# A change to a kernel

A Trainium2 kernel in Tile. Each change is traced through the code before it is run; then its result is given, and at the end why.

## The inputs

From the reference program:

~~~python
D_MODEL = 1024
BATCH = 1
SEQ = 256
DEPTH = 2
HEAD_DIM = 64
ROPE_DIM = HEAD_DIM // 4
ROPE_THETA = 500000.0
NORM_EPS = 1e-6
NEG_INF = -1e30
FORCE_SCORE = 1e6
MOBA_HEADS = D_MODEL // (2 * HEAD_DIM)
MOBA_BLOCK = 256
MOBA_TOPK = 3
MOBA_QCHUNK = 32
DIFF_HEADS = D_MODEL // (4 * HEAD_DIM)
DIFF_VDIM = 2 * HEAD_DIM
DIFF_QCHUNK = 128
MOBA_W = MOBA_HEADS * HEAD_DIM
DIFF_QK_W = DIFF_HEADS * 2 * HEAD_DIM
DIFF_V_W = DIFF_HEADS * DIFF_VDIM
EVEN_IN = 3 * MOBA_W + 2 * DIFF_QK_W + DIFF_V_W
EVEN_MIX = MOBA_W + DIFF_V_W
NSA_HEADS = D_MODEL // HEAD_DIM
NSA_GROUP = 4
NSA_KV_HEADS = NSA_HEADS // NSA_GROUP
CMP_BLOCK = 32
CMP_STRIDE = 16
CMP_HIDDEN = 256
SLC_BLOCK = 64
SLC_TOPN = 16
WINDOW = 512
NSA_QCHUNK = 16
NSA_Q_W = NSA_HEADS * HEAD_DIM
NSA_KV_W = NSA_KV_HEADS * HEAD_DIM
ODD_IN = NSA_Q_W + 6 * NSA_KV_W + 3 * NSA_HEADS
ODD_MIX = NSA_Q_W
MOE_GROUPS = 4
MOE_PER_GROUP = 4
MOE_EXPERTS = MOE_GROUPS * MOE_PER_GROUP
MOE_TOPK = 2
MOE_FF = 256
DEPTH_2 = 1
def setup_inputs(seed=0):
    out = dict(first_inputs(seed))
    for name, value in second_inputs(seed + 1).items():
        if name != "x":
            out[name + "_2"] = value
    return out
def setup_inputs(seed=0):
    import zlib
    import numpy as np
    out = dict(_drawn_inputs(seed))
    spreads = {}
    factors = {'norm1_g': 8.0,
     'norm2_g': 3.541,
     'ev_lambda': 8.0,
     'ev_subln_g': 6.379,
     'od_cmp_pos': 5.244,
     'od_cmp_b1': 8.0,
     'od_cmp_b2': 27.39,
     'moe_bg': 6.619,
     'moe_be': 8.0,
     'b_mod_2': 3.979,
     'conv_b_2': 5.006,
     'd_skip_2': 5.72,
     'ssd_norm_w_2': 6.205,
     'forget_b_2': 25.776,
     'b_router_group_2': 18.442,
     'b_router_expert_2': 56.318,
     'ln2_b_2': 2.822}
    for name, (base, spread) in spreads.items():
        noise = np.random.default_rng([zlib.crc32(name.encode()), seed]).standard_normal(out[name].shape)
        drawn = base * np.exp(spread * noise) if base else spread * noise
        out[name] = jnp.asarray(drawn.astype(out[name].dtype))
    for name, factor in factors.items():
        out[name] = (out[name] * factor).astype(out[name].dtype)
    return out
~~~

## The kernel

This version passes the check below. Parts that the changes do not touch are left out, as marked.

~~~python
import math
from contextlib import ExitStack, contextmanager
import concourse.bass as bass
import concourse.tile as tile
from concourse import mybir
from concourse.masks import make_identity
from concourse._compat import with_exitstack
F32 = mybir.dt.float32
F32R = mybir.dt.float32r
BF16 = mybir.dt.bfloat16
I32 = mybir.dt.int32
AF = mybir.ActivationFunctionType
OP = mybir.AluOpType
AX = mybir.AxisListType
ET = mybir.EngineType
P = 128
D = 1024
NT = 2
KB = D // P
HD = 64
NE = 16
CAP = 64
NEG = -1e30
NORM_EPS = 1e-6
LN_EPS = 1e-5
ALPHA = 2.0 ** 0.25
LAMBDA_INIT = 0.8 - 0.6
MORE_MAX = NT * P * 2 // (CAP + 1)
EXTRA_AT = 8
MIX_CAP = (10, 22, 34)
MOE_AT = (14, 27, 36)
LATER_AT = 12
GN = 4
NRING = 9
NLATE = 4
LATE_END = 4
GELU_C = math.sqrt(2.0 / math.pi)
@with_exitstack
def transformer_kernel(ctx: ExitStack, tc: tile.TileContext, A, out, stages=None):
    nc = tc.nc
    PE, ACT, DVE, POOL = nc.tensor, nc.scalar, nc.vector, nc.gpsimd
    def on(s):
        return stages is None or s in stages
    cp = ctx.enter_context(tc.tile_pool(name="cp", bufs=1))
    ring = ctx.enter_context(tc.tile_pool(name="ring", bufs=NRING))
    keep = ctx.enter_context(tc.tile_pool(name="keep", bufs=1))
    ps = ctx.enter_context(tc.tile_pool(name="ps", bufs=1, space=bass.MemoryType.PSUM))
    class Phase:
        pool = None
        def tile(self, *a, **k):
            return self.pool.tile(*a, **k)
    wk = Phase()
    @contextmanager
    def phase(name):
        with tc.tile_pool(name=name, bufs=1) as p:
            wk.pool = p
            yield
            wk.pool = None
    def f32(ap):
        return ap.bitcast(F32)
    def mm(o, l, r, start, stop):
        return PE.matmul(o, l, r, start=start, stop=stop, skip_group_check=True)
    def psA(name="pa"):
        return ps.tile([P, 512], F32, tag="pa", name=name, bufs=4)
    def psB(name="pb"):
        return ps.tile([P, 512], F32, tag="pb", name=name, bufs=4)
    def big(shape, dt=F32, name="big"):
        return keep.tile(shape, dt, tag="b8", name=name, bufs=5)
    def mid(shape, dt=F32, name="mid"):
        return wk.tile(shape, dt, tag="b4", name=name, bufs=NMID[0])
    def sml(shape, dt=F32, name="sml"):
        return keep.tile(shape, dt, tag="s", name=name, bufs=6)
    def row(name="row"):
        return keep.tile([P, 512], F32, tag="row", name=name, bufs=3)
    def tiny(shape, dt=F32, name="tiny"):
        return keep.tile(shape, dt, tag="tiny", name=name, bufs=20)
    NMID, NPR = [4], [3]
    late = [0]
    def rtile(name):
        if late[0]:
            late[0] += 1
            if (late[0] - 2) % (NRING + NLATE) >= NRING:
                return wk.tile([P, 2048], F32, tag="w2", name=name, bufs=NLATE)
        return ring.tile([P, 2048], F32, tag="w", name=name)
    def wtile(src, a, b, name="w"):
        step = 2048 // b
        out = []
        for a0 in range(0, a, step):
            n = min(step, a - a0)
            v = rtile(name)[:, :n * b].rearrange("p (a b) -> p a b", b=b)
            nc.sync.dma_start(v, src[:, a0:a0 + n])
            out += [v[:, j] for j in range(n)]
        return out
    ident = cp.tile([P, P], F32, name="ident")
    make_identity(nc, ident)
    identb = cp.tile([P, P], BF16, name="identb")
# ... lines 97 to 99 left out
    maskq = cp.tile([P, P], BF16, name="maskq")
    DVE.tensor_scalar(maskq, diff, 0.0, NEG, op0=OP.is_gt, op1=OP.mult)
    maskt = cp.tile([P, P], BF16, name="maskt")
    DVE.tensor_scalar(maskt, diff, 0.0, NEG, op0=OP.is_lt, op1=OP.mult)
    uinc = cp.tile([P, P], F32, name="uinc")
    DVE.tensor_scalar(uinc, diff, 0.0, None, op0=OP.is_ge)
    ustr = cp.tile([P, P], BF16, name="ustr")
    DVE.tensor_scalar(ustr, diff, 0.0, None, op0=OP.is_gt)
    ones = cp.tile([P, P], F32, name="ones")
    DVE.memset(ones, 1.0)
    mhalf = cp.tile([P, 1], F32, name="mhalf")
    DVE.memset(mhalf, -0.5)
    onesb = cp.tile([P, P], BF16, name="onesb")
    DVE.memset(onesb, 1.0)
    iota_c = cp.tile([P, CAP], F32, name="iota_c")
    POOL.iota(iota_c, pattern=[[1, CAP]], base=0, channel_multiplier=0, allow_small_or_imprecise_dtypes=True)
    iota_e = cp.tile([P, NE], F32, name="iota_e")
    POOL.iota(iota_e, pattern=[[1, NE]], base=0, channel_multiplier=0, allow_small_or_imprecise_dtypes=True)
    more = NT * P // CAP - 1
    iota_x = cp.tile([P, NE, more], F32, name="iota_x")
    POOL.iota(iota_x, pattern=[[-more, NE], [-1, more]], base=NE * more, channel_multiplier=0,
              allow_small_or_imprecise_dtypes=True)
    thr = cp.tile([P, NE, more], F32, name="thr")
    POOL.iota(thr, pattern=[[0, NE], [CAP, more]], base=CAP, channel_multiplier=0,
              allow_small_or_imprecise_dtypes=True)
    rank4 = cp.tile([P, 4], F32, name="rank4")
    POOL.iota(rank4, pattern=[[-1, 4]], base=4, channel_multiplier=0, allow_small_or_imprecise_dtypes=True)
    x = cp.tile([P, NT, D], F32, name="x")
    cT = {}
    def load_c(key, q):
        r = tiny([P, KB], name="craw" + key)
        q.dma_start(r, A[key].rearrange("o (p kb) -> p (o kb)", kb=KB))
        th = tiny([P, KB], name="cth" + key)
        ACT.activation(th, r, AF.Tanh, scale=0.5)
        DVE.scalar_tensor_tensor(th, th, 1.0, r, op0=OP.add, op1=OP.mult)
        t = cp.tile([P, KB, 32], F32, name="ct" + key)
        POOL.memset(t, 0.0)
        DVE.tensor_scalar(t[:, :, 0], th, 0.5, None, op0=OP.mult)
        cT[key] = t
    load_c("c", nc.sync)
    bcol = cp.tile([P, 3, 6, KB], F32, name="bcol")
    gcol = cp.tile([P, 2, 2, KB], F32, name="gcol")
    brow = cp.tile([48, P], F32, name="brow")
    DVE.memset(brow, 0.0)
    def load_bias(l, q):
        b = A["ada_b"][l] if l < 2 else A["b_mod_2"][0]
        q.dma_start(bcol[:, l], b.rearrange("(v p kb) -> p v kb", v=6, kb=KB))
        for a in range(2):
            q.dma_start(brow[16 * l + 8 * a:16 * l + 8 * a + 8],
                        b[(3 * a + 2) * D:(3 * a + 3) * D].rearrange("(j d) -> j d", d=P))
# ... lines 150 to 154 left out
    rope = cp.tile([P, NT, 2, 16], F32, name="rope")
    nc.scalar.dma_start(rope, A["rope"].rearrange("(t p) a b -> p t a b", p=P))
    prm = cp.tile([P, P], F32, name="prm")
    convw = cp.tile([P, 80], F32, name="convw")
    subln = cp.tile([P, 1], F32, name="subln")
    wr = cp.tile([P, 3, KB, 20], F32, name="wr")
    br = cp.tile([P, 3, 20], F32, name="br")
    def load_router(l):
        for c0, c1, w, b in ((0, 4, "moe_wg", "moe_bg"), (4, 20, "moe_we", "moe_be")) if l < 2 else \
                ((0, 4, "w_router_group_2", "b_router_group_2"), (4, 20, "w_router_expert_2", "b_router_expert_2")):
            i = l if l < 2 else 0
            nc.sync.dma_start(wr[:, l, :, c0:c1], A[w][i].rearrange("(p kb) n -> p kb n", kb=KB))
            nc.sync.dma_start(br[:, l, c0:c1], A[b][i].partition_broadcast(P))
    def load_mix0():
        nc.sync.dma_start(subln, A["ev_subln_g"].rearrange("o p -> p o"))
        load_router(0)
        load_bias(1, nc.sync)
    def load_rest():
        load_c("c_2", nc.sync)
        load_bias(2, nc.sync)
        load_router(1)
        load_router(2)
        prm_r = sml([P, P], name="prm_r")
        POOL.memset(prm_r, 0.0)
        nc.sync.dma_start(prm_r[0:64], A["conv_w_2"][0].rearrange("j (cb p) -> (j cb) p", p=P))
        nc.sync.dma_start(prm_r[64:80], A["conv_b_2"][0].rearrange("(cb p) -> cb p", p=P))
        nc.sync.dma_start(prm_r[80:88], A["ssd_norm_w_2"][0].rearrange("(cb p) -> cb p", p=P))
        nc.sync.dma_start(prm_r[88:120], A["od_cmp_pos"][0].rearrange("k (j h) d -> (k j) (h d)", h=2))
        nc.sync.dma_start(prm_r[121:122, 0:64], A["od_cmp_b2"][0, 0:1])
        nc.sync.dma_start(prm_r[121:122, 64:128], A["od_cmp_b2"][0, 0:1])
        pp = psB("pprm")
        PE.transpose(pp[:, :P], prm_r, ident)
        DVE.tensor_copy(prm, pp[:, :P])
        DVE.tensor_scalar(convw, prm[:, 0:80], 0.5, None, op0=OP.mult)
    tasks = []
    def ada_w(l):
        return A["ada_w"][l] if l < 2 else A["w_mod_2"][0]
    def gemv(l, v, hf):
        c0 = v * D + hf * 512
        wt = wtile(ada_w(l)[:, c0:c0 + 512].rearrange("(p kb) n -> p kb n", kb=KB), KB, 512, name="wada")
        acc = row("acc")
        c = cT["c" if l < 2 else "c_2"]
        if on_pe[0]:
            p = psB("pgemv")
            for k in range(2):
                for j in range(4):
                    mm(p[32 * j:32 * j + 32], c[:, 2 * j + k], wt[2 * j + k], k == 0, k == 1)
            ACT.activation(acc, p, AF.Copy)
        else:
            DVE.tensor_scalar(acc, wt[0], c[:, 0, 0:1], None, op0=OP.mult)
            for kb in range(1, KB):
                DVE.scalar_tensor_tensor(acc, wt[kb], c[:, kb, 0:1], acc, op0=OP.mult, op1=OP.add)
        return acc
    def mod_cols(l, v, name, finish):
        t = cp.tile([P, KB], F32, name="mc" + name)
        def half(hf):
            acc = gemv(l, v, hf).rearrange("q (p kb) -> q kb p", kb=KB)
            p = psB("pmod")
            s = slice(64 * hf, 64 * hf + 64)
            for kb in range(KB):
                mm(p[s, kb:kb + 1], acc[:, kb], ones[:, 0:1], True, True)
            finish(t[s], p[s, :KB], s)
        for hf in range(2):
            tasks.append(lambda hf=hf: half(hf))
        return t
    def mod_shift(l, v, name):
        return mod_cols(l, v, name, lambda o, p, s: DVE.tensor_add(o, p, bcol[s, l, v]))
    def mod_scale(l, v, i, name):
        def finish(o, p, s):
            DVE.scalar_tensor_tensor(o, p, 1.0, bcol[s, l, v], op0=OP.add, op1=OP.add)
            if l < 2:
                DVE.tensor_mul(o, o, gcol[s, i, l])
        return mod_cols(l, v, name, finish)
    def mod_gate(l, v, name, plus):
        out_ = {}
        def half(hf):
            if hf == 0:
                out_["g"] = keep.tile([P, D], F32, tag="gate", name="gate" + name, bufs=2)
            acc = gemv(l, v, hf)
            p = psB("pgate")
            s = slice(hf * 512, (hf + 1) * 512)
            r = 16 * l + 8 * ((v - 2) // 3) + 4 * hf
            mm(p, ones, acc, True, False)
            for j in range(4):
                mm(p[:, j * P:(j + 1) * P], ident[0:48, r + j:r + j + 1].to_broadcast([48, P]), brow, False, j == 3)
            ACT.activation(out_["g"][:, s], p, AF.Copy, bias=plus)
        for hf in range(2):
            tasks.append(lambda hf=hf: half(hf))
        return lambda: out_["g"]
    done = [0]
    cap = [36]
    on_pe = [True]
    def fill(n=1, pe=False):
        on_pe[0] = pe
        while n > 0 and tasks and done[0] < cap[0]:
            tasks.pop(0)()
            done[0] += 1
            n -= 1
    def fill_to(n):
        cap[0] = max(cap[0], n)
        fill(n - done[0], True)
    def pow_rstd(o, i, scale, eps):
        DVE.tensor_scalar(o, i, scale, eps, op0=OP.mult, op1=OP.add)
        POOL.tensor_tensor(o, o, mhalf[:, 0:1].to_broadcast(o.shape) if len(o.shape) == 2 else mhalf[:, 0:1, None].to_broadcast(o.shape),
                           op=OP.pow)
    def rms_stats(src):
        ss = tiny([P, NT, 2], name="ss")
        for hf in range(2):
            for t in range(NT):
                ACT.activation(row("junk"), src[:, t, hf * 512:(hf + 1) * 512], AF.Square,
                               accum_out=ss[:, t, hf:hf + 1])
        r = tiny([P, NT], name="rstd")
        DVE.tensor_add(r, ss[:, :, 0], ss[:, :, 1])
        pow_rstd(r, r, 1.0 / D, NORM_EPS)
        return r, None
    def ln_stats(src):
        mv = tiny([P, NT, 2], name="mv")
        st = [tiny([P, 2, 6], name="bn") for t in range(NT)]
        for hf in range(2):
            for t in range(NT):
                DVE.bn_stats(st[t][:, hf], src[:, t, hf * 512:(hf + 1) * 512])
        for t in range(NT):
            DVE.bn_aggr(mv[:, t], st[t])
        r = tiny([P, NT], name="rstd")
        pow_rstd(r, mv[:, :, 1], 1.0, LN_EPS)
        nb = tiny([P, NT], name="nb")
        DVE.scalar_tensor_tensor(nb, mv[:, :, 0], -1.0, r, op0=OP.mult, op1=OP.mult)
        return r, nb
    def stats(src, kind):
        return (rms_stats if kind == "rms" else ln_stats)(src)
    def normed(src, st):
        r, nb = st
        xn = big([P, NT, KB, P], name="xn")
        for t in range(NT):
# ... lines 289 to 299 left out
    def split_to(hi, lo, src, eng=None):
        ACT.activation(hi, src, AF.Copy)
        DVE.tensor_sub(lo, src, f32(hi))
    def transposed(xn, k2, ps_):
        p = ps_("ptr")
        for j in range(2):
            for t in range(NT):
                PE.transpose(p[:, j * 256 + t * P: j * 256 + (t + 1) * P], xn[:, t, 2 * k2 + j], ident)
        return p
# ... lines 309 to 327 left out
    def split_w(wv, n, name="ws"):
        hi = keep.tile([P, 512], F32R, tag="whi", name=name + "h", bufs=3)[:, :n]
        lo = keep.tile([P, 512], F32R, tag="wlo", name=name + "l", bufs=3)[:, :n]
        ACT.activation(hi, wv, AF.Copy)
        DVE.tensor_sub(lo, wv, f32(hi))
        return hi, lo
    def projA(h, src, n, kbs, k0=0):
        hi, lo = h
        wt = wtile(src[:, k0:], kbs - k0, n)
        if k0:
            wt = wtile(src[:, :k0], k0, n) + wt
        pt = [psA(f"pA{t}") for t in range(NT)]
        order = [(k0 + i) % kbs for i in range(kbs)]
        for kb in order:
            wh, wl = split_w(wt[kb], n)
            for t in range(NT):
                ts_ = slice(t * P, (t + 1) * P)
# ... lines 345 to 348 left out
    def projB(h, src, n, small=False):
        hi, lo = h
        if small:
            wv = wk.tile([P, KB, 48], F32, tag="wsm", name="wsm", bufs=1)[:, :, :n]
            for c0, s in src:
                nc.sync.dma_start(wv[:, :, c0:c0 + s.shape[2]], s)
            wt = [wv[:, kb] for kb in range(KB)]
        else:
            wt = wtile(src, KB, n)
        nb = (n + P - 1) // P
        pt = [psA(f"pB{m}")[:, :256] for m in range(nb)]
        for kb in range(KB):
            wh, wl = split_w(wt[kb], n)
            for m in range(nb):
                c = slice(m * P, min(n, (m + 1) * P))
# ... lines 364 to 367 left out
        return [pt[m][0:min(P, n - m * P)] for m in range(nb)]
    def w_cols(w, c0, n):
        return w[:, c0:c0 + n].rearrange("(p kb) n -> p kb n", kb=KB)
    def w_nat(w, c0, n):
        return w[:, c0:c0 + n].rearrange("(kb p) n -> p kb n", p=P)
    def out_proj(oT, w, kbs, evac, k0=0):
        for hf in range(2):
            pt = projA(oT, w_nat(w, hf * 512, 512), 512, kbs, k0)
            for t in range(NT):
                evac(t, hf, pt[t])
    def resid(gate_, alpha):
        def f(t, hf, p):
            gate = gate_()
            s = slice(hf * 512, (hf + 1) * 512)
            tmp = row("rtmp")
            DVE.tensor_mul(tmp, p, gate[:, s])
            if alpha == 1.0:
                (POOL if t == 0 else DVE).tensor_add(x[:, t, s], x[:, t, s], tmp)
            else:
                DVE.scalar_tensor_tensor(x[:, t, s], x[:, t, s], alpha, tmp, op0=OP.mult, op1=OP.add)
        def all_(t, hf, p):
            if t is not None:
                return f(t, hf, p)
            for hf in range(2):
                for t in range(NT):
                    f(t, hf, p[t][hf])
        return all_
    def apply_rope(v, t, nh):
        T = v[:, :nh, 0:16]
        a = wk.tile([P, 16, 16], F32, tag="ropa", name="ropa", bufs=1)[:, :nh]
        b = wk.tile([P, 16, 16], F32, tag="ropb", name="ropb", bufs=1)[:, :nh]
        cos = rope[:, t, 0][:, None, :].to_broadcast([P, nh, 16])
        nsin = rope[:, t, 1, 0:8][:, None, :].to_broadcast([P, nh, 8])
        psin = rope[:, t, 1, 8:16][:, None, :].to_broadcast([P, nh, 8])
        POOL.tensor_mul(a, T, cos)
        POOL.tensor_mul(b[:, :, 0:8], T[:, :, 8:16], nsin)
        POOL.tensor_mul(b[:, :, 8:16], T[:, :, 0:8], psin)
        POOL.tensor_add(T, a, b)
    def evac_qk(pt, dst, nh, scale, rope_n):
        for t in range(NT):
            ACT.activation(dst[:, t], pt[t][:, :nh * HD].rearrange("p (h d) -> p h d", d=HD), AF.Copy, scale=scale)
            if rope_n:
                apply_rope(dst[:, t], t, rope_n)
    def evac_v(pt, dst, n):
        for t in range(NT):
            DVE.tensor_copy(dst[:, t], pt[t][:, :n])
# ... lines 414 to 428 left out
    def softmax_pair(qa, ka, normalise=True):
        pr = wk.tile([P, 2, 384], F32, tag="pr", name="pr", bufs=NPR[0])
# ... lines 431 to 446 left out
    def scale_p(pr, h, s0, s1):
        DVE.tensor_scalar(pr[:, h, 0:P], pr[:, h, 0:P], s0, None, op0=OP.mult)
        DVE.tensor_scalar(pr[:, h, P:384], pr[:, h, P:384], s1, None, op0=OP.mult)
    evn = [0]
    def prob_T(prh):
        p = psB("ppt")
        for j in range(3):
            PE.transpose(p[:, j * P:(j + 1) * P], prh[:, j * P:(j + 1) * P], ident)
        d = wk.tile([P, 384], F32, tag="prT", name="prT", bufs=4)
        evn[0] += 1
        if evn[0] % 2:
            ACT.activation(d, p[:, :384], AF.Copy)
        else:
            DVE.tensor_copy(d, p[:, :384])
        return d
    def pv(o, v, prT, start=True, stop=True):
        mm(o[:, 0:256], v(0), prT[:, 0:256], start, False)
        mm(o[:, P:256], v(1), prT[:, 256:384], False, stop)
    def pipelined(n, start, finish, ahead):
        got = {}
        for i in range(n + ahead):
            if i < n:
                got[i] = start(i)
            if i >= ahead:
                finish(i - ahead, got.pop(i - ahead))
    def attn_heads(npair, qa, ka, v, oh, ol, i0, after=None, ahead=1):
        def start(i):
            return softmax_pair([qa(2 * i), qa(2 * i + 1)], [ka(2 * i), ka(2 * i + 1)])
        def finish(i, got):
            pr, ri = got
            if after:
                after(i)
            po = psB("po")
            for h in range(2):
                scale_p(pr, h, ri[:, 0, h:h + 1], ri[:, 1, h:h + 1])
                prT = prob_T(pr[:, h])
                pv(po[h * HD:(h + 1) * HD], lambda t, hh=2 * i + h: v(t, hh), prT)
            split_to(oh[:, i0 + i], ol[:, i0 + i], po[:, :256])
        pipelined(npair, start, finish, ahead)
    def moe(l, kind, sc, sh, W, ff, gate, alpha, need, later=None):
        fb = ff // P
        wsc = wk.tile([P, KB, 20], F32, tag="wsc", name="wsc", bufs=1)
        DVE.tensor_mul(wsc, wr[:, l], sc[:, :, None].to_broadcast([P, KB, 20]))
        p = psB("pcst")
        for kb in range(KB):
            mm(p[:, 0:20], sh[:, kb:kb + 1].to_broadcast([P, P]), wr[:, l, kb], kb == 0, kb == KB - 1)
        if kind == "ln":
            for kb in range(KB):
                mm(p[:, 32:52], ones, wsc[:, kb], kb == 0, kb == KB - 1)
        cst = wk.tile([P, 2, 20], F32, tag="cst", name="cst", bufs=1)
        DVE.tensor_add(cst[:, 0], p[:, 0:20], br[:, l])
        if kind == "ln":
            DVE.tensor_copy(cst[:, 1], p[:, 32:52])
        st = stats(x, kind)
        xT = big([P, KB, NT * P], name="xT")
        xv = x.rearrange("q t (p kb) -> q t kb p", kb=KB)
        for k2 in range(KB // 2):
            p = transposed(xv, k2, psA)
            if k2 % 2 == 0:
                ACT.activation(xT[:, 2 * k2:2 * k2 + 2], p.rearrange("p (a b) -> p a b", b=256), AF.Copy)
            else:
                DVE.tensor_copy(xT[:, 2 * k2:2 * k2 + 2], p.rearrange("p (a b) -> p a b", b=256))
        pl = psB("pl")
        for kb in range(KB):
            for t in range(NT):
                mm(pl[:, t * 32:t * 32 + 20], xT[:, kb, t * P:(t + 1) * P], wsc[:, kb], kb == 0 and t == 0,
                   kb == KB - 1)
        xn = normed(x, st)
        xh = big([P, NT, KB, P], F32R, name="xnh")
        xl = big([P, NT, KB, P], F32R, name="xnl")
        for t in range(NT):
            ACT.activation(xh[:, t], xn[:, t], AF.Copy)
            (DVE if t == 0 else POOL).tensor_sub(xl[:, t], xn[:, t], f32(xh[:, t]))
        fill_to(MOE_AT[l])
        lg = tiny([P, NT, 20], name="lg")
        r, nb = st
        for t in range(NT):
            DVE.scalar_tensor_tensor(lg[:, t], pl[:, t * 32:t * 32 + 20], r[:, t:t + 1], cst[:, 0],
                                     op0=OP.mult, op1=OP.add)
            if nb is not None:
                DVE.scalar_tensor_tensor(lg[:, t], cst[:, 1], nb[:, t:t + 1], lg[:, t], op0=OP.mult, op1=OP.add)
        def first_of(v, m, oh):
            c = tiny([P, NT, 4], name="fo")
            DVE.tensor_tensor(c, v, m[:, :, None].to_broadcast([P, NT, 4]), op=OP.is_ge)
            DVE.tensor_mul(c, c, rank4[:, None, :].to_broadcast([P, NT, 4]))
            cm = tiny([P, NT], name="fom")
            DVE.tensor_reduce(cm, c, axis=AX.X, op=OP.max)
            DVE.tensor_tensor(oh, c, cm[:, :, None].to_broadcast([P, NT, 4]), op=OP.is_equal)
        gl = lg[:, :, 0:4]
        gm = tiny([P, NT], name="gm")
        DVE.tensor_reduce(gm, gl, axis=AX.X, op=OP.max)
        goh = tiny([P, NT, 4], name="goh")
        first_of(gl, gm, goh)
        prod = tiny([P, NT, 4, 4], name="prod")
        DVE.tensor_mul(prod, lg[:, :, 4:20].rearrange("p t (g j) -> p t g j", j=4),
                       goh[:, :, :, None].to_broadcast([P, NT, 4, 4]))
        elg = tiny([P, NT, 4], name="elg")
        DVE.tensor_reduce(elg, prod.rearrange("p t g j -> p t j g"), axis=AX.X, op=OP.add)
        m1 = tiny([P, NT], name="m1")
        DVE.tensor_reduce(m1, elg, axis=AX.X, op=OP.max)
        oh1 = tiny([P, NT, 4], name="oh1")
        first_of(elg, m1, oh1)
        el2 = tiny([P, NT, 4], name="el2")
        DVE.scalar_tensor_tensor(el2, oh1, NEG, elg, op0=OP.mult, op1=OP.add)
        m2 = tiny([P, NT], name="m2")
        DVE.tensor_reduce(m2, el2, axis=AX.X, op=OP.max)
# ... lines 553 to 569 left out
        G = big([P, NT, NE * CAP], F32R, name="G")
        def slots(e0, n):
            for t in range(NT):
                DVE.tensor_tensor(G[:, t, e0 * CAP:(e0 + n) * CAP].rearrange("p (e c) -> p e c", c=CAP),
                                  iota_c[:, None, :].to_broadcast([P, n, CAP]),
                                  posm[:, t, e0:e0 + n, None].to_broadcast([P, n, CAP]), op=OP.is_equal)
        slots(0, GN)
        over = wk.tile([P, NE, more], F32, tag="over", name="over", bufs=1)
# ... lines 578 to 620 left out
        def slot_w(g, e, o, p):
            for t in range(NT):
                mm(p[0:CAP, o:o + 1], f32(g(t)), combf[:, t, e:e + 1], t == 0, t == NT - 1)
        def weights(e):
            def of(n, k):
                v = W[n][e]
                if len(v.shape) == 3:
                    v = v.rearrange("o a b -> (o a) b")
                return v.rearrange("(p k) n -> p k n", k=k)
            return [(of(n, k), k, c) for n, k, c in (("gate", KB, ff), ("up", KB, ff), ("down", fb, D))]
        def loaded(e):
            return [wtile(*a, "we") for a in weights(e)]
        def loaded_late(e):
            def one(src, k, c):
                n, have = 1024 // c, {}
                def get(i):
                    if i // n not in have:
                        v = wk.tile([P, 2048], F32, tag="w2", name="wx", bufs=NLATE)[:, :n * c]
                        v = v.rearrange("p (a b) -> p a b", b=c)
                        nc.scalar.dma_start(v, src[:, i // n * n:i // n * n + n])
                        have[i // n] = v
                    return have[i // n][:, i % n]
                return get
            return [one(*a) for a in weights(e)]
        def up_part(w, xg):
            ph = psB("ph")
            for kb in range(KB):
                mm(ph[0:64, :ff], xg(kb), w[0](kb), kb == 0, kb == KB - 1)
                mm(ph[64:128, :ff], xg(kb), w[1](kb), kb == 0, kb == KB - 1)
            return ph
        def act_part(ph, csi):
            gp, up = ph[0:64, :ff], ph[64:128, :ff]
            th = row("th")[0:CAP, :ff]
            ACT.activation(th, gp, AF.Tanh, scale=0.5)
            DVE.scalar_tensor_tensor(th, th, 1.0, gp, op0=OP.add, op1=OP.mult)
            a = wk.tile([CAP, 512], F32, tag="act", name="act", bufs=1)[:, :ff]
            DVE.scalar_tensor_tensor(a, th, csi, up, op0=OP.mult, op1=OP.mult)
            return a
        def slots_T(g):
            p = psB("pS")
            for t in range(NT):
                PE.transpose(p[0:CAP, t * P:(t + 1) * P], f32(g(t)), ident)
            S = wk.tile([P, NT * P], F32R, tag="S", name="S", bufs=3)
            ACT.activation(S[0:CAP], p[0:CAP, :256], AF.Copy)
            DVE.tensor_copy(S[CAP:P], f32(S[0:CAP]))
            return S
        def act_T(a):
            pT = psB("paT")
            av = a.rearrange("q (p f) -> q f p", f=fb)
            for f in range(fb):
                PE.transpose(pT[:, f * CAP:(f + 1) * CAP], av[:, f], ident[:CAP, :CAP])
            aT = wk.tile([P, 4 * CAP], F32, tag="aT", name="aT", bufs=2)[:, :fb * CAP]
            ACT.activation(aT, pT[:, :fb * CAP], AF.Copy)
            return aT
        def down_part(w, aT):
            py = psB("py")
            for f in range(fb):
                for hf in range(2):
                    mm(py[64 * hf:64 * hf + 64], aT[:, f * CAP:(f + 1) * CAP], w[2](f)[:, hf * 512:(hf + 1) * 512],
                       f == 0, f == fb - 1)
            y = [keep.tile([P, 512], F32R, tag=("whi", "wlo")[hf], name=f"y{hf}", bufs=3) for hf in range(2)]
            for hf in range(2):
                s, o = slice(64 * hf, 64 * hf + 64), slice(64 - 64 * hf, 128 - 64 * hf)
                ACT.activation(y[hf][s], py[s], AF.Copy)
                DVE.tensor_sub(y[hf][o], py[s], f32(y[hf][s]))
            return y
        def scatter(S, y, first, last):
            for t in range(NT):
                for hf in range(2):
                    mm(yacc[t][hf], S[:, t * P:(t + 1) * P], y[hf], first, last)
        def extra():
            top = tiny([P, 1], name="xtop")
            DVE.tensor_reduce(top, over.rearrange("p e b -> p (e b)"), axis=AX.X, op=OP.max)
            this = wk.tile([P, NE, more], F32, tag="xthis", name="xthis", bufs=1)
# ... lines 695 to 698 left out
            def pick(o, v):
                tmp = tiny([P, NE], name="xpick")
                DVE.tensor_mul(tmp, v, eoh)
                DVE.tensor_reduce(o, tmp, axis=AX.X, op=OP.add)
# ... lines 703 to 712 left out
            Gb = wk.tile([P, NT, CAP], F32R, tag="Gb", name="Gb", bufs=1)
# ... lines 714 to 732 left out
            cb = tiny([CAP, 1], name="csb")
            DVE.tensor_scalar(cb, p[0:CAP, 0:1], 0.5, None, op0=OP.mult)
            S = slots_T(lambda t: Gb[:, t])
            a = act_part(up_part(w, lambda kb: xb[:, kb]), cb)
            scatter(S, down_part(w, act_T(a)), False, False)
        cs = tiny([CAP, NE], name="cs")
        def slot_ws(e0, n):
            p = psB("pcs")
            for e in range(e0, e0 + n):
                slot_w(lambda t: G[:, t, e * CAP:(e + 1) * CAP], e, e, p)
            DVE.tensor_scalar(cs[:, e0:e0 + n], p[0:CAP, e0:e0 + n], 0.5, None, op0=OP.mult)
        xg = {0: big([P, KB, GN * CAP], name="xg")}
        for k2 in range(KB // 2):
            gather(xg[0], 0, k2)
        yacc = [[psA(f"yacc{t}{hf}") for hf in range(2)] for t in range(NT)]
        late[0] = 1
        st_ = {}
        for e in range(NE + 2):
            if e < NE:
                w = [w_.__getitem__ for w_ in loaded(e)]
                g, i = divmod(e, GN)
                ph = up_part(w, lambda kb: xg[g][:, kb, i * CAP:(i + 1) * CAP])
                if i == 0:
                    slot_ws(g * GN, GN)
                a = act_part(ph, cs[:, e:e + 1])
            if 0 <= e - 1 < NE:
                pw, aT, S = st_[e - 1]
                st_[e - 1] = S, down_part(pw, aT)
            if e < NE:
                S = slots_T(lambda t: G[:, t, e * CAP:(e + 1) * CAP])
                if e == 0:
                    slots(GN, NE - GN)
                if g + 1 < NE // GN:
                    if i == 0:
                        xg[g + 1] = big([P, KB, GN * CAP], name="xg")
                    gather(xg[g + 1], (g + 1) * GN, i)
            if e >= 2:
                S_, y = st_.pop(e - 2)
                scatter(S_, y, e == 2, e == NE + 1)
            if e < NE:
                st_[e] = w, act_T(a), S
            if e == LATE_END:
                late[0] = 0
            if e == LATER_AT and later:
                later()
            if e == EXTRA_AT:
                n = nc.values_load(nover_i[0:1, 0:1], engines=(ET.PE, ET.Activation, ET.DVE, ET.SP))
                for i in range(MORE_MAX):
                    with tc.If(n > i):
                        extra()
        fill_to(need)
        resid(gate, alpha)(None, None, yacc)
    def first_moe(l):
        moe(l, "rms", m[l]["sc2"], m[l]["sh2"],
            dict(gate=A["moe_w_gate"][l], up=A["moe_w_up"][l], down=A["moe_w_down"][l]), 256, m[l]["g2"], 1.0,
            12 * l + 12, load_rest if l == 0 else None)
    def even_mixer(h, gate):
        w = A["ev_w_in"][0]
        lp = sml([P, 4, 64], name="lp")
        nc.sync.dma_start(lp, A["ev_lambda"].partition_broadcast(P).rearrange("p o a b -> p (o a) b"))
        lpr = sml([P, 2, 64], name="lpr")
        lpv = lp.rearrange("p (a b) d -> p a b d", b=2)
        DVE.tensor_mul(lpr, lpv[:, :, 0], lpv[:, :, 1])
        le = tiny([P, 2], name="le")
        DVE.tensor_reduce(le, lpr, axis=AX.X, op=OP.add)
# ... lines 798 to 801 left out
        def proj(c):
            return projA(h, w_cols(w, c * 512, 512), 512, KB)
        def hd(T):
            return lambda n: T[64 * (n % 2):64 * (n % 2) + 64, n // 2]
        oh = big([P, KB, NT * P], F32R, name="oTh")
        ol = big([P, KB, NT * P], F32R, name="oTl")
# ... lines 808 to 810 left out
        kb = mid([P, NT, 8, HD], name="kb")
# ... lines 812 to 838 left out
        def d_start(i):
            return softmax_pair([q2(2 * i), q2(2 * i + 1)], [k2(2 * i), k2(2 * i + 1)])
# ... lines 841 to 875 left out
        va = late["va"]
        attn_heads(4, hd(late["qT"]), hd(late["kT"]), lambda t, n: va[:, t, n * HD:(n + 1) * HD], oh, ol, 0,
                   lambda i: norm_ob() if i == 0 else fill())
        fill_to(6)
        out_proj((oh, ol), A["ev_w_out"][0], KB, resid(gate, 1.0), 4)
    def odd_mixer(h, gate):
        w = A["od_w_in"][0]
        pg = projB(h, [(0, w_cols(w, 2560, 48))], 48, small=True)[0]
        gT = wk.tile([48, 256], F32, tag="gT", name="gT", bufs=1)
        ACT.activation(gT, pg, AF.Tanh, scale=0.5)
        gt = wk.tile([P, NT, 48], F32, tag="gtk", name="gtk", bufs=1)
# ... lines 887 to 891 left out
        def proj(c):
            return projA(h, w_cols(w, c * 512, 512), 512, KB)
        def dup_T(src, nh, evac):
            for i in range(0, nh, 2):
                p = psB("pdup")
                for j in range(2):
                    for t in range(NT):
                        PE.transpose(p[0:HD, j * 256 + t * P:j * 256 + (t + 1) * P], src[:, t, i + j], ident)
                evac(i, p[0:HD].rearrange("p (a b) -> p a b", b=256))
# ... lines 901 to 904 left out
        def evac_c(i, p):
            ACT.activation(kc2[0:64, i:i + 2, 0:256], p, AF.Copy)
            DVE.tensor_copy(kc2[64:128, i:i + 2, 0:255], kc2[0:64, i:i + 2, 1:256])
        dup_T(kcv, 8, evac_c)
        blk = big([P, 2, 16, 64], name="blk")
        for s in range(2):
            for g in range(4):
                src = kc2[:, 4 * s + g, 0:1]
                v = bass.AP(tensor=src.tensor, offset=src.offset, ap=[src.ap[0], [2, 16], [16, 15]])
                DVE.tensor_tensor(blk[:, s, :, g * 15:(g + 1) * 15], v,
                                  prm[:, 88 + 16 * s:104 + 16 * s, None].to_broadcast([P, 16, 15]), op=OP.add)
        w1 = [wtile(A["od_cmp_w1"][0, s].rearrange("(j p) f -> p j f", p=P), 16, 256, name="cw1")
              for s in range(2)]
        pc = psB("pcmp")
# ... lines 919 to 940 left out
        w2 = wk.tile([P, 2, 2, HD], F32, tag="cw2", name="cw2", bufs=1)
        nc.sync.dma_start(w2, A["od_cmp_w2"][0].rearrange("s (f p) e -> p s f e", p=P))
        w2d = wk.tile([P, 2, 2, HD], F32, tag="cw2d", name="cw2d", bufs=1)
# ... lines 944 to 947 left out
        kcT = wk.tile([P, 60], F32, tag="kcT", name="kcT", bufs=1)
        DVE.tensor_scalar(kcT, p[:, 0:60], prm[:, 121:122], None, op0=OP.add)
        b2v = wk.tile([16, HD], F32, tag="b2v", name="b2v", bufs=1)
        nc.sync.dma_start(b2v, A["od_cmp_b2"][0, 1].partition_broadcast(16))
        vc = wk.tile([P, 4, HD], F32, tag="vc", name="vc", bufs=1)
# ... lines 953 to 959 left out
        b2b = wk.tile([P, HD], F32, tag="b2b", name="b2b", bufs=1)
# ... lines 961 to 976 left out
            def evac_k(i, p, s=s):
                ACT.activation(kwT[0:64, i:i + 2, s], p, AF.Copy)
                DVE.tensor_copy(kwT[64:128, i:i + 2, s], kwT[0:64, i:i + 2, s])
            dup_T(kv, 4, evac_k)
            POOL.tensor_copy(vw[:, s], kv[:, :, 4:8].rearrange("p t h d -> p t (h d)"))
        cmask = wk.tile([P, NT, 15], F32, tag="cmask", name="cmask", bufs=1)
        POOL.iota(cmask, pattern=[[P, NT], [-16, 15]], base=-31, channel_multiplier=1,
                  allow_small_or_imprecise_dtypes=True)
        cval = wk.tile([P, NT], F32, tag="cval", name="cval", bufs=1)
# ... lines 986 to 988 left out
        for t in range(NT):
# ... lines 990 to 996 left out
            e = wk.tile([P, 16, 32], F32, tag="ec", name="ec", bufs=1)
# ... lines 998 to 1017 left out
        def o_start(n):
# ... lines 1019 to 1031 left out
            pr = wk.tile([P, 2, 384], F32, tag="pr", name="pr", bufs=NPR[0])
# ... lines 1033 to 1042 left out
        def o_finish(n, got):
# ... lines 1044 to 1049 left out
            for s in range(2):
                scale_p(pr, s, ri[:, 0, s:s + 1], ri[:, 1, s:s + 1])
                prT = prob_T(pr[:, s])
                pv(o, lambda t: vw[:, s, t, g * HD:(g + 1) * HD], prT, False, s == 1)
            if n % 2:
                split_to(oh[:, i], ol[:, i], po[i][:, :256])
                fill()
        pipelined(16, o_start, o_finish, 1)
        fill_to(18)
        out_proj((oh, ol), A["od_w_out"][0], KB, resid(gate, 1.0))
    OFF = [0]
    for s in (1024, 2048, 16, 512, 512, 512, 8, 1024, 1024):
        OFF.append(OFF[-1] + s)
    def hybrid_mixer(h, emit):
        w = A["w_in_2"][0]
        pd = projB(h, [(0, w_cols(w, OFF[2], 16)), (16, w_cols(w, OFF[6], 8))], 24, small=True)[0]
        bcol = wk.tile([24, 2], F32, tag="bcol", name="bcol", bufs=1)
# ... lines 1067 to 1071 left out
        def t24(nm):
            return sml([24, 256], name=nm)
# ... lines 1074 to 1087 left out
        dtn = wk.tile([P, NT, 24], F32, tag="dtn", name="dtn", bufs=1)
        DVE.tensor_copy(dtn, p[:, :48].rearrange("p (t n) -> p t n", t=NT))
        alog = wk.tile([P, 16], F32, tag="alog", name="alog", bufs=1)
        nc.sync.dma_start(alog, A["a_log_2"][0].partition_broadcast(P))
        ACT.activation(alog, alog, AF.Exp)
        a = wk.tile([P, NT, 16], F32, tag="adt", name="adt", bufs=1)
# ... lines 1094 to 1102 left out
        cum = wk.tile([P, 64], F32, tag="cum", name="cum", bufs=1)
        DVE.tensor_copy(cum, p[:, 0:64])
        nF = cum[:, 0:16].rearrange("p (t h) -> p t h", t=NT)
        toend = wk.tile([P, 3, 16], F32, tag="toend", name="toend", bufs=1)
# ... lines 1107 to 1112 left out
        def conv_block(cb, pt, dst):
            ub = wk.tile([P, 260], F32, tag="ub", name="ub", bufs=1)
            POOL.memset(ub[:, 0:3], 0.0)
            ACT.activation(ub[:, 3:259], pt, AF.Copy)
            v = sml([P, 256], name="cv")
            DVE.tensor_scalar(v, ub[:, 0:256], convw[:, cb:cb + 1], convw[:, 64 + cb:65 + cb], op0=OP.mult, op1=OP.add)
            for j in range(1, 4):
                DVE.scalar_tensor_tensor(v, ub[:, j:j + 256], convw[:, 16 * j + cb:16 * j + cb + 1], v,
                                         op0=OP.mult, op1=OP.add)
            th = sml([P, 256], name="cth")
            ACT.activation(th, v, AF.Tanh)
            DVE.scalar_tensor_tensor(dst, th, 1.0, v, op0=OP.add, op1=OP.mult)
        def conv_chunk(c):
            pts = projB(h, w_cols(w, OFF[1] + c * 512, 512), 512)
            for m, pt in enumerate(pts):
                cb = 4 * c + m
                dst = xsT[:, cb] if c < 2 else (bT if c == 2 else cTt)[:, m]
                conv_block(cb, pt, dst)
            fill()
        qk = []
        for c in range(2):
# ... lines 1134 to 1145 left out
            T = big([66, 8, 256], name=f"augT{c}")
            for i in range(0, 8, 2):
# ... lines 1148 to 1153 left out
                else:
                    DVE.tensor_copy(T[:, i:i + 2], p[:66].rearrange("p (a b) -> p a b", b=256))
            qk.append(T)
        vf = mid([P, NT, 512], name="vf")
        evac_v(projA(h, w_cols(w, OFF[5], 512), 512, KB), vf, 512)
        oh = mid([P, 4, 256], F32R, name="ofh")
        ol = mid([P, 4, 256], F32R, name="ofl")
        attn_heads(4, lambda n: qk[0][:, n], lambda n: qk[1][:, n], lambda t, n: vf[:, t, n * HD:(n + 1) * HD],
                   oh, ol, 0, lambda i: conv_chunk((2, 3, 0, 1)[i]) if i < 3 else None)
        conv_chunk(1)
        cbm = big([P, 4, 384], name="cbm")
# ... lines 1165 to 1177 left out
        dsk_r = wk.tile([P, 16], F32, tag="dskr", name="dskr", bufs=1)
        nc.sync.dma_start(dsk_r, A["d_skip_2"][0].partition_broadcast(P))
        dsk = wk.tile([P, 8], F32, tag="dsk", name="dsk", bufs=1)
        for j in range(2):
            DVE.tensor_copy(dsk[64 * j:64 * j + 64], dsk_r[64 * j:64 * j + 64, j:16:2])
        nw = wk.tile([P, 8], F32, tag="nw", name="nw", bufs=1)
        DVE.tensor_copy(nw, prm[:, 80:88])
        for b in range(8):
            py = psA("py_ssd")
            for hh in range(2):
# ... lines 1188 to 1194 left out
                dm = wk.tile([P, 384], F32, tag="prT", name="dm", bufs=4)
# ... lines 1196 to 1205 left out
        g2s = wk.tile([P, 256], F32, tag="g2s", name="g2s", bufs=1)
# ... lines 1207 to 1232 left out
        def gated_proj(oT, wo, kbs, off, evac):
            for hf in range(2):
                s = slice(hf * 512, (hf + 1) * 512)
                gt = mid([P, NT, 512], name="sig")
                pt = projA(h, w_cols(w, off + hf * 512, 512), 512, KB)
                for t in range(NT):
                    ACT.activation(gt[:, t], pt[t], AF.Tanh, scale=0.5)
                    POOL.tensor_scalar(gt[:, t], gt[:, t], 1.0, None, op0=OP.add)
                pt = projA(oT, w_nat(wo, hf * 512, 512), 512, kbs)
                for t in range(NT):
                    evac(t, s, pt[t], gt[:, t])
        def ev_att(t, s, p, gt):
            DVE.scalar_tensor_tensor(mg[:, t, s], p, 0.5, gt, op0=OP.mult, op1=OP.mult)
        def ev_ssd(t, s, p, gt):
            tmp = row("stmp")
            DVE.scalar_tensor_tensor(tmp, p, rss[:, t:t + 1], gt, op0=OP.mult, op1=OP.mult)
            DVE.tensor_add(mg[:, t, s], mg[:, t, s], tmp)
# ... lines 1250 to 1253 left out
        for i in range(0, KB, 2):
# ... lines 1255 to 1259 left out
            split_to(mh[:, i:i + 2], ml[:, i:i + 2], p.rearrange("p (a b) -> p a b", b=256))
        fill_to(30)
        out_proj((mh, ml), A["w_o_2"][0], KB, emit)
    def rows(tiles, *vs):
        for t, v in zip(tiles, vs):
            nc.sync.dma_start(t, v.partition_broadcast(P))
        return tiles
# ... lines 1267 to 1280 left out
    def ada(l):
        plus = 0.0 if l < 2 else 1.0
        return dict(sh1=mod_shift(l, 0, f"sh1{l}"), sc1=mod_scale(l, 1, 0, f"sc1{l}"),
                    g1=mod_gate(l, 2, f"g1{l}", plus), sh2=mod_shift(l, 3, f"sh2{l}"),
                    sc2=mod_scale(l, 4, 1, f"sc2{l}"), g2=mod_gate(l, 5, f"g2{l}", plus))
    m = [ada(l) for l in range(3)]
    for l in range(2):
        if l == 0 and not on("mix0"):
            load_mix0()
        if l or not on("mix0"):
            fill_to(12 * l + 4)
        if on(f"mix{l}"):
            with phase(f"mix{l}"):
                NMID[0] = (6, 4)[l]
                h = to_T(normed(x, stats(x, "rms")), m[l]["sc1"], m[l]["sh1"], None if l else lambda: fill_to(4))
                cap[0] = MIX_CAP[l]
                (even_mixer if l == 0 else odd_mixer)(h, m[l]["g1"])
        fill_to(12 * l + 10)
        if on(f"moe{l}"):
            with phase(f"moe{l}"):
                first_moe(l)
        else:
            if l == 0:
                load_rest()
            fill_to(12 * l + 12)
    if on("fin"):
        fg = big([P, D], name="fg")
        nc.sync.dma_start(fg, A["final_g"].partition_broadcast(P))
        r, _ = rms_stats(x)
        for t in range(NT):
            DVE.scalar_tensor_tensor(x[:, t], x[:, t], r[:, t:t + 1], fg, op0=OP.mult, op1=OP.mult)
    fill_to(28)
    if on("mix2"):
        with phase("mix2"):
# ... lines 1315 to 1317 left out
            deep_norm(*rows([mid([P, D], name="lng"), mid([P, D], name="lnb")], A["ln1_g_2"][0], A["ln1_b_2"][0]))
    fill_to(34)
    if on("moe2"):
        ln = []
        with phase("moe2"):
            def later():
                t = big([P, 2, D], name="lnp")
                ln.extend(rows([t[:, 0], t[:, 1]], A["ln2_g_2"][0], A["ln2_b_2"][0]))
# ... lines 1326 to 1329 left out
    else:
        fill_to(36)
        for t in range(NT):
            nc.sync.dma_start(out[0, t * P:(t + 1) * P], x[:, t])
_INS = ['x', 'c', 'norm1_g', 'norm2_g', 'final_g', 'ada_w', 'ada_b', 'ev_w_in', 'ev_w_out', 'ev_lambda',
# ... lines 1335 to 1340 left out
def rope_table():
    import numpy as np
    pos = np.arange(256, dtype=np.float32)
    inv = (np.float32(500000.0) ** (-np.arange(0, 16, 2, dtype=np.float32) / np.float32(16))).astype(np.float32)
    ang = pos[:, None] * inv[None, :]
    c, s = np.cos(ang), np.sin(ang)
    t = np.stack([np.concatenate([c, c], 1), np.concatenate([-s, s], 1)], 1)
    return np.ascontiguousarray(t.astype(np.float32))
def build(inputs, stages=None):
    import numpy as np
    import concourse.bacc as bacc
    nc = bacc.Bacc("TRN2", target_bir_lowering=False, num_devices=1)
    arrays, A = {}, {}
    for name in _INS + ["rope"]:
        a = rope_table() if name == "rope" else np.ascontiguousarray(inputs[name])
        arrays[f"in_{name}_dram"] = a
        A[name] = nc.dram_tensor(f"in_{name}_dram", a.shape, mybir.dt.from_np(a.dtype), kind="ExternalInput").ap()
    out = nc.dram_tensor("out_0_dram", (1, 256, 1024), F32, kind="ExternalOutput").ap()
    with tile.TileContext(nc) as tc:
        transformer_kernel(tc, A, out, stages)
    return nc, arrays
def kernel(**inputs):
    from concourse.bass_utils import run_bass_kernel_spmd
    nc, arrays = build(inputs)
    r = run_bass_kernel_spmd(nc, [arrays], core_ids=[0])
    return r.results[0]["out_0_dram"]
~~~

## The check

Each version is built for the chip and then run in the instruction-level simulator with its race detector on. The run must end, and the outputs must be finite and agree with the reference within bounds. A version can fail by a data race, a semaphore race, a deadlock, NaN or inf, wrong values, a read of memory that it has not written, or a refusal by the build. The simulator fills memory that was never written with NaN and refuses most reads of bytes that still belong to an earlier tile. Tile gives a tile its slot at its first write; tiles of one tag take their slots in the order in which the code first writes them, while other ready work may be reordered; a deadlock over slots is found when the kernel is built.

## Change 1, to the kernel above

~~~diff
--- before.py
+++ after.py
@@ -189,9 +189,10 @@
     tasks = []
     def ada_w(l):
         return A["ada_w"][l] if l < 2 else A["w_mod_2"][0]
-    def gemv(l, v, hf):
+    def ada_load(l, v, hf):
         c0 = v * D + hf * 512
-        wt = wtile(ada_w(l)[:, c0:c0 + 512].rearrange("(p kb) n -> p kb n", kb=KB), KB, 512, name="wada")
+        return wtile(ada_w(l)[:, c0:c0 + 512].rearrange("(p kb) n -> p kb n", kb=KB), KB, 512, name="wada")
+    def gemv(l, wt):
         acc = row("acc")
         c = cT["c" if l < 2 else "c_2"]
         if on_pe[0]:
@@ -207,15 +208,15 @@
         return acc
     def mod_cols(l, v, name, finish):
         t = cp.tile([P, KB], F32, name="mc" + name)
-        def half(hf):
-            acc = gemv(l, v, hf).rearrange("q (p kb) -> q kb p", kb=KB)
+        def half(hf, wt):
+            acc = gemv(l, wt).rearrange("q (p kb) -> q kb p", kb=KB)
             p = psB("pmod")
             s = slice(64 * hf, 64 * hf + 64)
             for kb in range(KB):
                 mm(p[s, kb:kb + 1], acc[:, kb], ones[:, 0:1], True, True)
             finish(t[s], p[s, :KB], s)
         for hf in range(2):
-            tasks.append(lambda hf=hf: half(hf))
+            tasks.append((lambda hf=hf: ada_load(l, v, hf), lambda wt, hf=hf: half(hf, wt)))
         return t
     def mod_shift(l, v, name):
         return mod_cols(l, v, name, lambda o, p, s: DVE.tensor_add(o, p, bcol[s, l, v]))
@@ -227,10 +228,10 @@
         return mod_cols(l, v, name, finish)
     def mod_gate(l, v, name, plus):
         out_ = {}
-        def half(hf):
+        def half(hf, wt):
             if hf == 0:
                 out_["g"] = keep.tile([P, D], F32, tag="gate", name="gate" + name, bufs=2)
-            acc = gemv(l, v, hf)
+            acc = gemv(l, wt)
             p = psB("pgate")
             s = slice(hf * 512, (hf + 1) * 512)
             r = 16 * l + 8 * ((v - 2) // 3) + 4 * hf
@@ -239,7 +240,7 @@
                 mm(p[:, j * P:(j + 1) * P], ident[0:48, r + j:r + j + 1].to_broadcast([48, P]), brow, False, j == 3)
             ACT.activation(out_["g"][:, s], p, AF.Copy, bias=plus)
         for hf in range(2):
-            tasks.append(lambda hf=hf: half(hf))
+            tasks.append((lambda hf=hf: ada_load(l, v, hf), lambda wt, hf=hf: half(hf, wt)))
         return lambda: out_["g"]
     done = [0]
     cap = [36]
@@ -247,12 +248,24 @@
     def fill(n=1, pe=False):
         on_pe[0] = pe
         while n > 0 and tasks and done[0] < cap[0]:
-            tasks.pop(0)()
+            load, compute = tasks.pop(0)
+            compute(load())
             done[0] += 1
             n -= 1
     def fill_to(n):
         cap[0] = max(cap[0], n)
         fill(n - done[0], True)
+    def fill_later(n):
+        todo = []
+        while done[0] < n and tasks:
+            load, compute = tasks.pop(0)
+            todo.append((compute, load()))
+            done[0] += 1
+        def rest():
+            on_pe[0] = True
+            for compute, wt in todo:
+                compute(wt)
+        return rest
     def pow_rstd(o, i, scale, eps):
         DVE.tensor_scalar(o, i, scale, eps, op0=OP.mult, op1=OP.add)
         POOL.tensor_tensor(o, o, mhalf[:, 0:1].to_broadcast(o.shape) if len(o.shape) == 2 else mhalf[:, 0:1, None].to_broadcast(o.shape),
@@ -517,7 +530,7 @@
         for t in range(NT):
             ACT.activation(xh[:, t], xn[:, t], AF.Copy)
             (DVE if t == 0 else POOL).tensor_sub(xl[:, t], xn[:, t], f32(xh[:, t]))
-        fill_to(MOE_AT[l])
+        ada_rest = fill_later(MOE_AT[l])
         lg = tiny([P, NT, 20], name="lg")
         r, nb = st
         for t in range(NT):
@@ -762,6 +775,7 @@
                 S = slots_T(lambda t: G[:, t, e * CAP:(e + 1) * CAP])
                 if e == 0:
                     slots(GN, NE - GN)
+                    ada_rest()
                 if g + 1 < NE // GN:
                     if i == 0:
                         xg[g + 1] = big([P, KB, GN * CAP], name="xg")
~~~

### Trace

1. The diff, hunk by hunk.
- `ada_load(l, v, hf)` now holds the `wtile` call (tag `w`, pool `ring`). `gemv(l, wt)` takes the tiles and keeps the `row` tile, the `pgemv` bank and the matmuls.
- `mod_cols.half` takes `wt`. Its task becomes a pair (load, compute).
- `mod_gate.half` changes in the same way; it touches tags `gate`, `row` and `pb`.
- `fill` pops a pair and runs `compute(load())`.
- `fill_later(n)` runs the loads up to count `n`, raises `done`, and returns `rest`, which sets `on_pe[0] = True` and runs the computes.
- In `moe`, `fill_to(MOE_AT[l])` becomes `ada_rest = fill_later(MOE_AT[l])`.
- `ada_rest()` is called at `e == 0`, after `slots(GN, NE - GN)`.

2. Names and closures. In both task lists `l` and `v` are arguments of the enclosing `mod_cols` or `mod_gate` call, so they are fixed per call, and `hf=hf` is bound by default. The pair unpacks as `load, compute`, and `compute(wt)` passes `wt` to the lambda's first parameter. `fill` still gives the old order: load, then compute. Shapes are unchanged: `wt` is a list of 8 views `[P, 512]`. No fault arises here.

3. Counters. `fill_later` does not raise `cap[0]`, where `fill_to` did. Can a later fill stop short? After moe 0, `fill_to(need)` with need 12 sets the cap to at least 12, and layer 1 then calls `fill_to(16)`, which raises it. After moe 1, need is 24 and `fill_to(28)` follows. Every later call that needs a count goes through `fill_to`, so no task is dropped.

4. Values of the deferred tasks. Tasks run 12 per layer: sh1 0,1; sc1 2,3; g1 4,5; sh2 6,7; sc2 8,9; g2 10,11. Moe 0 enters with `done` = 10 and defers 10 to 13, that is g2 of layer 0 and sh1 of layer 1. The gate is read only in `resid(gate, alpha)(None, None, yacc)` after the loop, so `out_["g"]` exists by then. The sc2 and sh2 that moe 0 reads are tasks 6 to 9, already done.

5. Ring tiles per task. `wtile(..., KB, 512)` has `step = 2048 // 512` = 4, so each task takes two `[P, 2048]` tiles of tag `w`. `NRING` is 9. A ring tile is released after its last accessor, here the `gemv` matmuls, and those are now traced in `ada_rest()`. Question: how many stay unreleased when the expert loop starts?
- Moe 0: tasks 10 to 13, 4 tasks, 8 tiles.
- Moe 1: `MIX_CAP[1]` is 22 and `fill_to(12 * l + 10)` is `fill_to(22)`, so `done` is 22. `MOE_AT[1]` is 27, so 5 tasks, 10 tiles.
- Moe 2: `fill_to(34)` precedes and `MOE_AT[2]` is 36, so 2 tasks, 4 tiles.
Moe 1 asks for 10 tiles from 9 slots before any of their readers is traced. This alone need not hang, because ready work may move ahead; the order in the other tags decides.

6. Expert 0 in moe 0. `late[0] = 1` is set just before, and `rtile` raises it to 2, so `(2 - 2) % 13` = 0 selects the ring. With `ff` = 256, gate needs one tile (step 8), up one, down one. Gate is the ninth ring tile and has a slot. Up is the tenth and waits for the first tile of task 10. Is that a cycle?
- `ph`'s first write is `mm(ph[0:64, :ff], xg(kb), w[0](kb), ...)`. It needs only the gate tile, so `ph` takes its `pb` slot.
- `pcs` of `slot_ws` and `pS` of `slots_T` need only `G`, `combf` and `ident`. They take the next `pb` slots.
- `pgemv` of task 10 is the next `pb` tile, within 4 banks. Its 8 matmuls read `cT` and both held tiles, and they do not need `acc`.
- These matmuls are ready and may be placed ahead of the blocked second `ph` matmul. They release two ring tiles, and up and down can load.
- `acc` shares tag `row` with `th`, and `th` is written first in the code; `th` needs `ph` complete, which is now possible.
So moe 0 has a way through if the scheduler pulls the matmuls forward. It is tight but not a certain cycle.

7. Expert 0 in moe 1, by slots. Number the ring tiles from the first deferred load.
- Tiles 1 and 2 belong to task 22, 3 and 4 to task 23, 5 and 6 to task 24, 7 and 8 to task 25, 9 and 10 to task 26.
- Tiles 1 to 9 fill the 9 slots, even if every earlier ring tile is released.
- Tile 10 (second half of task 26) waits for the release of one of tiles 1 to 9.
- Tile 11 is expert 0's gate weight; tag order puts its first write after tile 10's, so it waits for a second release.
- Every reader of tiles 1 to 9 is a `gemv` matmul in `ada_rest()`. The only one that can be first is task 22's, which writes its `pgemv`.

8. Can task 22's matmuls go ahead of expert 0? `pgemv` is `psB("pgemv")`, tag `pb`. Code order of first writes in that tag within `e = 0`:
- `ph`, by the matmul that reads `w[0](0)`, which is tile 11;
- `pcs`;
- `pS`;
- `pgemv`.
Tiles of one tag are first written in code order. `pgemv` therefore cannot be written before `ph`. Could a free bank help? There are four, but the order holds whatever is free. Could `on_pe` be false, so that the DVE branch reads the tiles instead? `rest` sets `on_pe[0] = True`; and the DVE branch would write `acc`, a `row` tile ordered behind `th`, which needs `ph` too.

9. The cycle, closed:
- `ph` first write waits for tile 11 to be loaded;
- tile 11 waits for two released slots (with tile 10);
- the release waits for task 22's matmuls into `pgemv`;
- `pgemv` first write waits for `ph` first write.
No line between `fill_later` and `ada_rest()` reads tiles 1 to 10. The left-out `gather` can add `psB` tiles, but it cannot read the `wt` views, which live only in `todo`. The other supply, tag `w2`, serves a tile only when `(late[0] - 2) % 13 >= 9`, that is from the tenth late tile, so tile 11 stays on the ring.

10. Moe 2, briefly. Four held tiles plus expert 0's three make 7 of 9, so expert 0 loads without waiting, and expert 1's third tile comes after `ada_rest()` in code order. No cycle there.

11. Weighing. Names, counts, the gate's lifetime and the arithmetic hold. No new unwritten read or unordered access appears, since each load still stands in the code before its compute, the deferred results are still written before the code that reads them, and Tile derives the dependencies from that order. Moe 0 is tight yet passable; moe 1 holds ten ring tiles against nine slots, with their release ordered behind a PSUM tile that needs the eleventh. The cycle follows from tag order on any schedule, so the forecast is a slot deadlock, which should be found at build.

Verdict before the run: it deadlocks (chance of passing: 5 in 100).

### Result

The version deadlocked.

~~~text
DeadlockException: Deadlock detected!
Tile wada_6187 (needed by I-6188, InstDMACopy from kernel.py::91) is waiting for a slot of tag 'w' of pool 'ring' (bufs=9); all of that tag's slots are held by wada_6169, wada_6171, wada_6173, wada_6175, wada_6177, wada_6179, wada_6181, wada_6183, wada_6185.
If the tiles on a line above must be live at the same time, raise bufs= for their tag or give some of them another tag.
  line 1378, in kernel: nc, arrays = build(inputs)
  line 1373, in build: with tile.TileContext(nc) as tc:
~~~

## Trying a fix

Steps 5 and 7 to 9 found this: `wada_6187` is layer 1's tenth deferred tile, and `wada_6169` to `wada_6185` hold all nine `ring` slots. A repair can bound the held loads; three tasks, six tiles, leave three slots for expert 0 and also remove moe 0's tight case.

~~~diff
--- before.py
+++ after.py
@@ -257,4 +257,5 @@
         fill(n - done[0], True)
     def fill_later(n):
+        fill_to(n - 3)
         todo = []
         while done[0] < n and tasks:
~~~

Moe 0 computes one task at once and moe 1 two; each then holds six tiles, and expert 0's three fill the nine slots. Moe 2 still holds four; if its experts are wider, gate and up should still load before `ada_rest()`. The remaining risk is an order cycle through `pb` or `row` around expert 0, but `th` and `ph` no longer need a deferred release. The cap rises only to counts at or below those of the old call. Chance of passing: 88 in 100.

The patched version passed the check.

The run confirms that the patched version is built, ordered and matches the reference; it was not run on a chip. The patch cures the fault for the check. It gives up the deferral of one task in moe 0 and two in moe 1. The moe 0 part was not needed to get past this deadlock: in the run of change 1, moe 0 deferred all four tasks and its eight tiles had been released when the build stopped in moe 1. Lower entries in `MOE_AT` are another place to mend.

## Why change 1 failed

The rule that decides is that tiles of one tag are first written in the order of the code; it is among the stated rules of the check. A load hoisted ahead of its compute keeps its slots until that compute, and here the compute is itself ordered behind code that needs an eleventh tile of the same tag, with nine slots and ten tiles already asked for. Before the change `fill_to(MOE_AT[l])` traced each task's compute right after its load, so the readers that release its tiles stood in the code ahead of expert 0 and were not queued behind its `ph`.

On a chip. The build stops while the instructions are being ordered, so no program exists and nothing reaches a chip.

The trace in hindsight. Steps 5, 7, 8 and 9 decided it, and they hold. The message stops at tile 10, which step 7 already had waiting; tile 11 is the next link in the same cycle.

Step 6's doubt about the first layer is settled: nine slots held by the second layer's `wada` tiles mean that the first layer's eight held tiles had been released, so it was ordered successfully.

Step 10's count of seven takes `ff` = 256 for the third layer, whose `moe` call is left out. The widths `[CAP, 512]` of `act` and `[P, 4 * CAP]` of `aT` leave room for `ff` = 512, where `wtile` would give expert 0 six tiles, ten with the four held. Even then gate and up need only four, so `ph` is not blocked. The patched version, which still defers both tasks there, supports the conclusion that there is no cycle, not the count.

To carry over. When loads are hoisted ahead of their computes, count the tiles held per tag against `bufs`, adding those the code in between needs, and check whether the releasing instructions write a tile of a tag queued behind that code.
